# A change to a kernel

A Trainium2 kernel in raw Bass. Each change is traced through the code before it is run; then its result is given, and at the end why.

## The inputs

From the reference program:

~~~python
D_MODEL = 1024
BATCH = 1
SEQ = 512
DEPTH = 1
RET_HEADS = 4
RET_DK = 64
RET_DV = 128
RET_CHUNK = 128
NSA_HEADS = 8
NSA_GROUPS = 2
NSA_HPG = NSA_HEADS // NSA_GROUPS
NSA_DH = 64
CMP_LEN = 32
CMP_STRIDE = 16
CMP_HIDDEN = 128
SLC_LEN = 64
SLC_TOPK = 16
WIN = 512
NSA_QB = 64
D_FF = ((8 * D_MODEL + 3 * 256 - 1) // (3 * 256)) * 256
ROPE_THETA = 10000.0
EPS = 1e-6
NEG = -1e30
FORCE = 1e6
IN_SIZES = (RET_HEADS * RET_DK, RET_HEADS * RET_DK, RET_HEADS * RET_DV, RET_HEADS * RET_DV,
            NSA_HEADS * NSA_DH,
            NSA_GROUPS * NSA_DH, NSA_GROUPS * NSA_DH,
            NSA_GROUPS * NSA_DH, NSA_GROUPS * NSA_DH,
            NSA_GROUPS * NSA_DH, NSA_GROUPS * NSA_DH,
            3 * NSA_HEADS)
IN_COLS = sum(IN_SIZES)
IN_SPLITS = tuple(int(v) for v in np.cumsum(IN_SIZES)[:-1])
MIX_WIDTH = RET_HEADS * RET_DV + NSA_HEADS * NSA_DH
kernel_name = 'hybrid_retention_nsa_block'
_drawn_inputs = setup_inputs
def setup_inputs(seed: int = 0) -> dict:
    key = jax.random.key(seed)
    k = jax.random.split(key, 20)
    def nrm(kk, shape, s):
        return jax.random.normal(kk, shape, jnp.float32) * s
    L, D, DH = DEPTH, D_MODEL, NSA_DH
    return {
        'x': nrm(k[0], (BATCH, SEQ, D), 1.0),
        'c': nrm(k[1], (BATCH, D), 1.0),
        'ln_mix_g': 1.0 + nrm(k[2], (L, D), 0.02),
        'ln_ffn_g': 1.0 + nrm(k[3], (L, D), 0.02),
        'w_ada': nrm(k[4], (L, D, 6 * D), 0.5 * D ** -0.5),
        'b_ada': nrm(k[5], (L, 6 * D), 0.01),
        'w_in': nrm(k[6], (L, D, IN_COLS), D ** -0.5),
        'cmp_pe_k': nrm(k[7], (L, CMP_LEN, DH), 0.02),
        'cmp_w1_k': nrm(k[8], (L, CMP_LEN * DH, CMP_HIDDEN), (CMP_LEN * DH) ** -0.5),
        'cmp_w2_k': nrm(k[9], (L, CMP_HIDDEN, DH), CMP_HIDDEN ** -0.5),
        'cmp_pe_v': nrm(k[10], (L, CMP_LEN, DH), 0.02),
        'cmp_w1_v': nrm(k[11], (L, CMP_LEN * DH, CMP_HIDDEN), (CMP_LEN * DH) ** -0.5),
        'cmp_w2_v': nrm(k[12], (L, CMP_HIDDEN, DH), CMP_HIDDEN ** -0.5),
        'w_out': nrm(k[13], (L, MIX_WIDTH, D), MIX_WIDTH ** -0.5),
        'w_ff_gate': nrm(k[14], (L, D, D_FF), D ** -0.5),
        'w_ff_up': nrm(k[15], (L, D, D_FF), D ** -0.5),
        'w_ff_down': nrm(k[16], (L, D_FF, D), D_FF ** -0.5),
        'ln_final_g': 1.0 + nrm(k[17], (D,), 0.02),
    }
def setup_inputs(seed=0):
    import zlib
    import numpy as np
    out = dict(_drawn_inputs(seed))
    spreads = {}
    factors = {'ln_mix_g': 8.0,
     'ln_ffn_g': 8.0,
     'b_ada': 5.059,
     'cmp_pe_k': 8.0,
     'cmp_w1_k': 4.308,
     'cmp_w2_k': 4.128,
     'cmp_pe_v': 51.091,
     'ln_final_g': 8.009}
    for name, (base, spread) in spreads.items():
        noise = np.random.default_rng([zlib.crc32(name.encode()), seed]).standard_normal(out[name].shape)
        drawn = base * np.exp(spread * noise) if base else spread * noise
        out[name] = jnp.asarray(drawn.astype(out[name].dtype))
    for name, factor in factors.items():
        out[name] = (out[name] * factor).astype(out[name].dtype)
    return out
~~~

## The kernel

This version passes the check below. Parts that the changes do not touch are left out, as marked.

~~~python
from contextlib import ExitStack
import numpy as np
import concourse.bass as bass
from concourse import mybir
F32 = mybir.dt.float32
F32R = mybir.dt.float32r
ALU = mybir.AluOpType
ACT = mybir.ActivationFunctionType
AX = mybir.AxisListType
P = 128
T, D, DFF = 512, 1024, 2816
TT, KT, FT = T // P, D // P, DFF // P
RH, RDK, RDV = 4, 64, 128
NH, NG, HPG, DH = 8, 2, 4, 64
CL, CS, CHID = 32, 16, 128
NC = T // CS - CL // CS + 1
CP = 32
# ... lines 18 to 31 left out
U_IN, U_OUT, U_GU, U_DOWN = UPC * len(CHUNKS), KT, 2 * FT, FT
U0_OUT = U_IN
U0_GU = U0_OUT + U_OUT
U0_DOWN = U0_GU + U_GU
UNITS = U0_DOWN + U_DOWN
OUT_TAIL = KT // 2
DOWN_TAIL = 3
# ... lines 39 to 60 stand in the diff
ADA_START = 16
ADA_UNITS = 13
ADA_LAST = 5 * KT
ADA_FFN = U0_GU + 8
ADA_OPS = 2 * ADA_START
K_ID, K_MASK, K_ROPE, K_CMASK, K_VALID, K_CROPE = 0, 128, 256, 768, 896, 900
# ... lines 67 to 69 left out
def chunk_of(u):
    return (u % 2, u // 2) if u < 2 * UPC else divmod(u, UPC)
# ... lines 72 to 87 left out
def block_kernel(nc, x, c, ln_mix_g, ln_ffn_g, w_ada, b_ada, w_in, cmp_pe_k, cmp_w1_k, cmp_w2_k,
# ... lines 89 to 102 left out
    with ExitStack() as ctx:
        KB = 1024
        BASE = 16512
        def at(name, shape, dt, kb):
            return nc.alloc_sbuf_tensor_at(name, shape, dt, offset=BASE + int(kb * KB))
        small_at = [112 * KB + 4160]
        def small(name, shape, dt=F32):
            kb = small_at[0] / KB
            small_at[0] += (4 * int(np.prod(shape[1:])) + 31) // 32 * 32
            return at(name, shape, dt, kb)
# ... lines 113 to 124 left out
        R = 122
        xT = at("xT", [P, KT, T], F32, R)
        early = at("early", [P, EARLY, D], F32, R + 16)
        xs = at("xs", [P, TT, D], F32, R + 54)
        hf = at("hf", [P, 2, T], F32, R + 70)
        junk = at("junk", [P, D], F32, R + 74)
        QTh = at("QTh", [P, HPG, T], F32R, R)
# ... lines 132 to 138 stand in the diff
        rv = at("rv", [P, TT, RH * RDV], F32, R + 36.125)
        rg = at("rg", [P, TT, RH * RDV], F32, R + 44.125)
        stage = at("stage", [P, TT, 512], F32, R + 54)
        rot = at("rot", [P, TT, 512], F32, R + 62)
        rt = at("rt", [P, 2, 512], F32, R + 70)
        twice = at("twice", [P, TT, 2 * NG, 2, DH], F32, R + 74)
        PT = at("PT", [P, 2, NG, T], F32, R + 54)
        MB = at("MB", [P, 2, HPG, P], F32R, R + 62)
        mix = at("mix", [P, 2, D], F32, R + 66)
        decay = at("decay", [P, RH, T], F32, R + 74)
        hTf = at("hTf", [P, 2, KT, T], F32, 0)
        masks = at("masks", [P, T], F32, R + 82)
        sc = at("sc", [P, NH, CP], F32, 104)
        pc = at("pc", [P, NH, CP], F32, 105)
        pcT = at("pcT", [P, NG, P], F32, 106)
# ... lines 154 to 159 stand in the diff
        act = at("act", [P, FT, T], F32, R + 16)
        ah = at("ah", [P, SPLIT, T], F32R, R + 60)
        al = at("al", [P, SPLIT, T], F32R, R + 68)
        xb = at("xb", [P, 2, D], F32, R + 76)
        sg = at("sg", [P, 2, T], F32, R + 76)
        h2 = at("h2", [P, 2, 4, P], F32, 108)
        BD = small("BD", [P, NG, HPG * DH])
        w2 = small("w2", [P, 2, DH])
        identR = small("identR", [P, P], F32R)
        maskR = small("maskR", [P, P], F32R)
        KCh = small("KCh", [P, NG, CP], F32R)
        KCl = small("KCl", [P, NG, CP], F32R)
        rows = at("rows", [P, P], F32, 108)
        cols = small("cols", [P, 88])
        cs = small("cs", [P, KT])
        mods = small("mods", [P, 4, KT])
        crow = at("crow", [KT, P], F32, R + 53.25)
        ones = at("ones", [P, P], F32, R + 52.125)
        onesR = at("onesR", [P, P], F32R, R + 53.25)
        ssq = small("ssq", [P, TT])
        part = small("part", [P, 3])
# ... lines 181 to 187 stand in the diff
        pbias = small("pbias", [P, 2])
        assert small_at[0] <= 122 * KB, small_at[0] / KB
        kcr = at("kcr", [CP, P], F32, R + 52.625)
        ident = cst[:, K_ID:K_ID + P]
        def ats(i, p):
# ... lines 193 to 198 stand in the diff
        def sem(name):
            return ctx.enter_context(nc.semaphore(name))
        raw_in = [sem(f"raw_in{i}") for i in range(RAW)]
        early_in = [sem(f"early_in{i}") for i in range(EARLY)]
        rows_in, biases_in, ident_in, const_in, w1_in, w2_in = sem("rows_in"), sem("biases_in"), sem("ident_in"), sem("const_in"), sem("w1_in"), sem("w2_in")
        bias1_in, bias2_in = sem("bias1_in"), sem("bias2_in")
        gfin_in, decay_in = sem("gfin_in"), sem("decay_in")
        x_in = [sem(f"x_in{t}") for t in range(TT)]
        xagain_in = sem("xagain_in")
        out_done = [sem(f"out_done{t}") for t in range(TT)]
        w_hi, w_lo, w_lo2, unit_used, ada_used = sem("w_hi"), sem("w_lo"), sem("w_lo2"), sem("unit_used"), sem("ada_used")
        ones_set, rowsT, cols_ok, c_silu, mod_sum, mod_read = (sem(n) for n in ("ones_set", "rowsT", "cols_ok", "c_silu", "mod_sum", "mod_read"))
        w_scaled = sem("w_scaled")
        h2b_ok, sqv_done = sem("h2b_ok"), sem("sqv_done")
        h_full = sem("h_full")
        sq_done, xn_done, xT_ps, xT_ok, h_hi, h_lo = (sem(n) for n in ("sq_done", "xn_done", "xT_ps", "xT_ok", "h_hi", "h_lo"))
        proj_ev, roped, rotT, rot_hi, rot_lo = (sem(n) for n in ("proj_ev", "roped", "rotT", "rot_hi", "rot_lo"))
        pe_cols, pairs_ps, pairs_ok, mlp1, mlp1_bias, mlp1_silu, mlp2, kc_rot, bd_ok, kcT, kcT_hi, kcT_lo = (
            sem(n) for n in ("pe_cols", "pairs_ps", "pairs_ok", "mlp1", "mlp1_bias", "mlp1_silu", "mlp2", "kc_rot", "bd_ok", "kcT", "kcT_hi", "kcT_lo"))
        rg_ok = sem("rg_ok")
# ... lines 219 to 225 stand in the diff
        o_ps, x1_ok, sq2, xb_ok, xbT, h2_ok, h2_hi, h2_lo = (sem(n) for n in ("o_ps", "x1_ok", "sq2", "xb_ok", "xbT", "h2_ok", "h2_hi", "h2_lo"))
        gate_ps, up_ps, sg_ok, act_ok, a_hi, a_lo, a_used = (sem(n) for n in ("gate_ps", "up_ps", "sg_ok", "act_ok", "a_hi", "a_lo", "a_used"))
        d_ps, x2_ok, sq3, y_ok, y_high = (sem(n) for n in ("d_ps", "x2_ok", "sq3", "y_ok", "y_high"))
        gates_ok = sem("gates_ok")
        xn_done2 = sem("xn_done2")
        c_in, cT = sem("c_in"), sem("cT")
        y_ps, y_scaled = sem("y_ps"), sem("y_scaled")
        dve_step = sem("dve_step")
        block = ctx.enter_context(nc.Block())
        def unit(u):
            if u < U0_OUT:
# ... lines 237 to 241 left out
            if u < U0_GU:
                k = u - U0_OUT
                return w_out[k * P:(k + 1) * P, :], lambda s: s
            if u < U0_DOWN:
                f, up = divmod(u - U0_GU, 2)
                w = w_ff_up if up else w_ff_gate
                return (w[:, f * P:(f + 1) * P].rearrange("(k p) n -> p k n", p=P),
                        lambda s: s.rearrange("p (k n) -> p k n", k=KT))
            f = u - U0_DOWN
            return w_ff_down[f * P:(f + 1) * P, :], lambda s: s
# ... lines 252 to 257 stand in the diff
            if t < TT - 1:
                return ps[:, 4 + t, 0:P], ps[:, 4 + t, P:280]
            return ps[:, 4, 280:280 + P], ps[:, 5, 280:432]
        def piece_count(t, n):
            return 2 * t + n + 1
        def split(u, n):
            if U0_OUT + KT - OUT_TAIL <= u < U0_GU:
                k = u - U0_OUT - KT + OUT_TAIL
                return wxh[:, k, 0:n], wxl[:, k, 0:n]
            return wh[:, u % SPLIT, 0:n], wl[:, u % SPLIT, 0:n]
        def wait_low(engine, u):
            if u < U0_GU:
                engine.wait_ge(w_lo, u + 1)
            else:
                engine.wait_ge(w_lo2, u - U0_GU + 1)
# ... lines 273 to 275 left out
        def _(sp):
            def refill(n):
                if n >= RAW:
                    kind, j = ring[n - RAW]
                    if kind == "w":
                        wait_low(sp, j)
                    else:
                        sp.wait_ge(ada_used, ada_ops(j))
                kind, j = ring[n]
                slot = n % RAW
                if kind == "w":
                    src, view = unit(j)
                    sp.dma_start(view(raw[:, slot, :]), src).then_inc(raw_in[slot], 16)
                else:
                    g, k = divmod(j, KT)
                    col = ADA[g] * D
                    sp.dma_start(raw[:, slot, :], w_ada[k * P:(k + 1) * P, col:col + D]).then_inc(raw_in[slot], 16)
            def load_early(j):
                if j >= EARLY:
                    sp.wait_ge(ada_used, ada_ops(j - EARLY))
# ... lines 296 to 300 left out
            sp.dma_start(crow[:, :], c.rearrange("(r n) -> r n", n=P)).then_inc(c_in, 16)
            sp.dma_start(cst[:, 0:P], consts[:, 0:P]).then_inc(ident_in, 16)
            for t in range(TT):
                sp.dma_start(xs[:, t, :], x[t * P:(t + 1) * P, :]).then_inc(x_in[t], 16)
            for kind, j in items:
# ... lines 306 to 308 left out
                if (kind, j) == ("w", 2):
                    sp.dma_start(cst[:, P:K_N], consts[:, P:K_N]).then_inc(const_in, 16)
                if kind == "w" and j in (9, 11):
                    sp.wait_ge(ada_used, ADA_OPS)
                    i = (j - 9) // 2
                    sp.dma_start(w1[:, i, :, :], (cmp_w1_k, cmp_w1_v)[i].rearrange("(j p) n -> p j n", p=P)).then_inc(w1_in, 16)
                if (kind, j) == ("w", 14):
                    sp.dma_start(masks[:, :], consts[:, K_N:K_N + T]).then_inc(masks_in, 16)
                if (kind, j) == ("w", U0_OUT):
                    sp.wait_ge(pairs_ps, 2 * NG)
                    sp.dma_start(decay[:, :, :], decays).then_inc(decay_in, 16)
                if (kind, j) == ("w", U0_GU + 38):
                    sp.wait_ge(mod_read, 10)
                    sp.dma_start(gfin[:, :], ln_final_g.partition_broadcast(P)).then_inc(gfin_in, 16)
                if (kind, j) == ("w", U0_GU - 1):
                    sp.wait_ge(st_ps, NG * STEPS)
                    sp.wait_ge(cs_ps, TT)
                    for t in range(TT):
                        sp.dma_start(x1[:, t, :], x[t * P:(t + 1) * P, :]).then_inc(xagain_in, 16)
                refill(ring.index((kind, j)))
            for t in range(TT):
                sp.wait_ge(y_ok, t + 1)
                sp.dma_start(out[t * P:(t + 1) * P, 0:HALF], xb[:, t % 2, 0:HALF]).then_inc(out_done[t], 16)
            for t in range(TT):
                sp.wait_ge(out_done[t], 32)
        @block.gpsimd
        def _(pool):
            pool.memset(rows[:, :], 0.0).then_inc(ones_set, 1)
            pool.memset(ones[:, :], 1.0).then_inc(ones_set, 1)
# ... lines 338 to 343 left out
            for dst, pe_ in ((56, cmp_pe_k), (72, cmp_pe_v)):
                pool.dma_start(rows[dst:dst + CL // 2, :].rearrange("j (l d) -> j l d", d=DH),
# ... lines 346 to 352 left out
                pool.tensor_tensor(lo, raw[:, slot, 0:n], hi.bitcast(F32), ALU.subtract).then_inc(w_lo2, 1)
            def power(n, buf):
                pool.wait_ge(var_ok, n)
                pool.tensor_tensor(buf, buf, expo[:, 0:buf.shape[1]], ALU.pow).then_inc(rstd_ok, 1)
            pool.wait_ge(ones_set, 4)
# ... lines 358 to 370 stand in the diff
                        power(N_X1 + t, rstd[:, t:t + 1])
                low(u)
            for t in range(TT):
                power(N_X2 + t, rstd[:, t:t + 1])
        @block.scalar
        def _(a):
            def wait_used(u):
                if u < U0_GU:
                    a.wait_ge(unit_used, u + 1)
                elif u < U0_DOWN:
                    f, up = divmod(u - U0_GU, 2)
# ... lines 382 to 384 left out
            def high(u):
# ... lines 386 to 392 left out
                if U0_OUT <= u < U0_GU or u >= U0_DOWN:
                    a.wait_ge(w_scaled, u - U0_OUT + 1 if u < U0_GU else U_OUT + u - U0_DOWN + 1)
                a.activation(split(u, n)[0], raw[:, slot, 0:n], ACT.Copy).then_inc(w_hi, 1)
# ... lines 396 to 409 left out
            a.activation(identR[:, :], ident, ACT.Copy).then_inc(consts_r, 1)
            a.wait_ge(rstd_ok, N_X)
            for t in (2, 3):
                a.activation(xs[:, t, :], xs[:, t, :], ACT.Copy, scale=rstd[:, t:t + 1]).then_inc(xn_done2, 1)
            def x_copy(k):
                a.wait_ge(xT_ps, k + 1)
                a.activation(xT[:, k, :], ps[:, k % 4, :], ACT.Copy).then_inc(xT_ok, 1)
# ... lines 417 to 422 left out
            for k in range(KT):
# ... lines 424 to 427 left out
                a.activation(hf[:, k % 2, :], xT[:, k, :], ACT.Identity, bias=mods[:, 1, k:k + 1],
                             scale=mods[:, 0, k:k + 1]).then_inc(h_full, 1)
                a.wait_ge(h_full, k + 1)
                a.activation(hTh[:, k, :], hf[:, k % 2, :], ACT.Copy).then_inc(h_hi, 1)
# ... lines 432 to 490 left out
            a.activation(maskR[:, :], cst[:, K_MASK:K_MASK + P], ACT.Copy).then_inc(consts_r, 1)
            a.wait_ge(ones_set, 2)
            a.activation(onesR[:, :], ones[:, :], ACT.Copy).then_inc(consts_r, 1)
            def key_high():
                a.wait_ge(kcT, 1)
                for g in range(NG):
                    ins = a.activation(KCh[:, g, :], ps[:, 7, 0:CP], ACT.Copy, scale=cst[:, K_GROUP + g:K_GROUP + g + 1])
                ins.then_inc(kcT_hi, 1)
            def cmp_exp(i):
                a.wait_ge(c_pre, i + 1)
                a.activation(pc[:, :, :], sc[:, :, :], ACT.Exp, scale=-1.0).then_inc(c_exp, 1)
            def cmp_copy(i):
                a.wait_ge(c_T, i + 1)
                a.activation(pcT[:, :, :], ps[:, 6, 0:2 * P].rearrange("p (g q) -> p g q", g=NG), ACT.Copy).then_inc(cT_ok, 1)
# ... lines 505 to 521 stand in the diff
                ins.then_inc(r_sq, 1)
            for v in range(U_IN):
                for ch in {7: [K_CMP], 8: [K_WIN], 12: [K_Q], 16: [K_RQK], 20: [K_RG]}.get(v, []):
                    evacuate(ch)
                if 2 * UPC <= v + 3 < U_IN:
# ... lines 527 to 531 left out
                if v == 15:
                    a.wait_ge(mlp1, 1)
                    hid = ps[:, 7, 0:2 * NG * CB].rearrange("p (i g n) -> p i g n", i=2, g=NG)
                    a.activation(pbias[:, :], hid[:, :, 0, CB - 1], ACT.Copy).then_inc(mlp1_bias, 1)
                    a.wait_ge(mlp1_bias, 1)
                    for kv in range(2):
                        ins = a.activation(hs[:, kv, :].rearrange("p (g n) -> p g n", g=NG), hid[:, kv, :, 0:CP], ACT.Silu,
# ... lines 539 to 543 left out
                    cmp_exp(0)
                if v == 22:
                    cmp_copy(0)
                if v == 23:
                    cmp_exp(1)
# ... lines 549 to 556 stand in the diff
                    cmp_copy(CT_AT[n])
                if n in SQ_AT:
                    ret_squares(SQ_AT[n])
                if n in M_AT:
# ... lines 561 to 566 stand in the diff
            for u in range(U0_OUT + SPLIT, U0_GU + SPLIT):
                high(u)
            def x1_square(t):
                a.wait_ge(x1_ok, t + 1)
                a.activation(xb[:, t % 2, :], x1[:, t, :], ACT.Square, accum_out=ssq[:, t:t + 1]).then_inc(sq2, 1)
            def modulate(t):
# ... lines 573 to 575 left out
                for k in range(4):
                    ins = a.activation(h2[:, 1, k, :], ps[:, 2 * t + 1, k * P:(k + 1) * P], ACT.Identity,
                                       bias=mods[:, 3, 4 + k:5 + k], scale=mods[:, 2, 4 + k:5 + k])
                ins.then_inc(h2b_ok, 1)
                a.wait_ge(h2b_ok, t + 1)
                a.activation(hTh[:, 4:8, t * P:(t + 1) * P], h2[:, 1], ACT.Copy).then_inc(h2_hi, 1)
                a.wait_ge(h2_ok, t + 1)
                a.activation(hTh[:, 0:4, t * P:(t + 1) * P], h2[:, 0], ACT.Copy).then_inc(h2_hi, 1)
# ... lines 584 to 588 left out
            def a_high(f):
# ... lines 590 to 592 left out
                a.activation(ah[:, f % SPLIT, :], act[:, f, :], ACT.Copy).then_inc(a_hi, 1)
# ... lines 594 to 605 left out
            def finish(t):
                a.wait_ge(y_scaled, piece_count(t, len(PIECES[t]) - 1))
                a.wait_ge(rstd_ok, N_X2 + t)
                a.activation(xb[:, t % 2, HALF:D], xb[:, t % 2, HALF:D], ACT.Copy, scale=rstd[:, t:t + 1]).then_inc(y_high, 1)
                a.wait_ge(y_high, t + 1)
                a.dma_start(out[t * P:(t + 1) * P, HALF:D], xb[:, t % 2, HALF:D]).then_inc(out_done[t], 16)
            for t in range(TT):
                for n, (c0, c1) in enumerate(PIECES[t]):
# ... lines 614 to 616 left out
                    a.activation(sqj[:, c0 % HALF:c0 % HALF + c1 - c0], x1[:, t, c0:c1], ACT.Square, accum_out=part[:, n:n + 1]).then_inc(sq3, 1)
# ... lines 618 to 621 left out
        def _(v_):
            d = v_
            steps = [0]
            def then(ins):
                steps[0] += 1
                ins.then_inc(dve_step, 1)
                d.wait_ge(dve_step, steps[0])
# ... lines 629 to 633 left out
            def ada_early(q, ops):
                for k in ops:
# ... lines 636 to 641 left out
                    if k == 0:
                        d.tensor_scalar(dst, src, cs[:, k:k + 1], None, ALU.mult).then_inc(ada_used, 1)
                    else:
                        d.wait_ge(ada_used, KT * q + k)
                        d.scalar_tensor_tensor(dst, src, cs[:, k:k + 1], dst, ALU.mult, ALU.add).then_inc(ada_used, 1)
            def ada(j):
# ... lines 648 to 655 left out
                if k == 0:
                    d.tensor_scalar(dst, raw[:, slot, :], cs[:, k:k + 1], None, ALU.mult).then_inc(ada_used, 1)
                else:
                    d.wait_ge(ada_used, ada_ops(j) - 1)
                    d.scalar_tensor_tensor(dst, raw[:, slot, :], cs[:, k:k + 1], dst, ALU.mult, ALU.add).then_inc(ada_used, 1)
            def mod_columns(n, i, c0, k0, k1, b_off, g_off):
                d.wait_ge(mod_sum, n)
                dst = mods[:, i, k0:k1]
                add = d.tensor_tensor(dst, ps[:, 7, c0:c0 + k1 - k0], cols[:, b_off + k0:b_off + k1], ALU.add)
# ... lines 665 to 673 left out
            d.tensor_scalar(rstd[:, :], ssq[:, :], 1.0 / D, EPS, ALU.mult, ALU.add).then_inc(var_ok, 1)
# ... lines 675 to 681 left out
            for t in range(TT // 2):
                d.tensor_scalar(xs[:, t, :], xs[:, t, :], rstd[:, t:t + 1], None, ALU.mult).then_inc(xn_done, 1)
            def mod_rows(n, ga, half, bank=7):
# ... lines 685 to 687 left out
                d.tensor_tensor(h, ps[:, bank, :], h, ALU.add).then_inc(mod_read, 1)
# ... lines 689 to 706 left out
            def scale_unit(u):
# ... lines 708 to 714 left out
                d.tensor_tensor(raw[:, slot, :], raw[:, slot, :], ga[:, :], ALU.mult).then_inc(w_scaled, 1)
# ... lines 716 to 725 left out
            def rope_chunk(r, tiles):
                for t in tiles:
# ... lines 728 to 733 left out
                    if r == 1:
# ... lines 735 to 737 left out
                        rotate(src, rope[:, t, :], NH, dst, lambda z: z.rearrange("p (g h) x -> p g h x", g=NG)).then_inc(roped, 1)
# ... lines 739 to 753 left out
            def compressed():
# ... lines 755 to 757 left out
                rotate(kc, cst[0:CP, K_CROPE:K_CROPE + P], NG, kcr[:, :].rearrange("p (g x) -> p g x", g=NG),
                       parts=CP).then_inc(kc_rot, 1)
# ... lines 760 to 766 left out
            def row_min(x, h):
                i = x // 2
                d.wait_ge(mx_ps, pair_count(x, HPG - 1 if i == 0 else h | 1 if i == 1 else h))
                w = (i + 1) * P
                c0 = h * w % T if i < 2 else 0
                for g in range(NG):
                    sp_ = ps[:, 4 + g, c0:c0 + w]
                    ins = d.tensor_tensor_reduce(out=sp_, in0=sp_, in1=masks[:, T - w:T], scale=1.0, scalar=3e38, op0=ALU.add, op1=ALU.min,
                                                 accum_out=mcol[:, x % 2, g * DH + h:g * DH + h + 1])
                ins.then_inc(mx_min, 1)
            def max_rows(x):
                d.wait_ge(mx_T, x + 1)
                d.tensor_tensor(MB[:, x % 2], ps[:, 4, 0:P].unsqueeze(1).broadcast_to([P, HPG, P]),
# ... lines 780 to 795 stand in the diff
                d.wait_ge(o_read, x + 1)
                d.wait_ge(c_mix, i + 1)
                y = mix[:, i % 2, 512:1024]
                d.tensor_tensor(y, y, tmpo[:, :], ALU.add).then_inc(b_mix, 1)
                d.wait_ge(b_mix, x + 1)
            def cmp_scores(i):
                d.wait_ge(cs_ps, i + 1)
                for g in range(NG):
                    ins = d.tensor_tensor(sc[:, g * HPG:(g + 1) * HPG, :],
                                          ps[:, 6, 0:2 * P].rearrange("p (h g n) -> p g h n", h=HPG, g=NG)[:, g],
                                          cmask[:, i, :].unsqueeze(1).broadcast_to([P, HPG, CP]), ALU.add)
                then(ins)
                then(d.tensor_reduce(mnc[:, :], sc[:, :, :], AX.X, ALU.min))
                d.tensor_tensor(sc[:, :, :], sc[:, :, :], mnc[:, :].unsqueeze(2).broadcast_to([P, NH, CP]), ALU.subtract).then_inc(c_pre, 1)
# ... lines 810 to 817 left out
            def cmp_out(i):
# ... lines 819 to 821 left out
                d.tensor_tensor(heads_view(mix[:, i % 2, 512:1024]), heads_view(ps[:, 7, :]),
                                mnc[:, :].unsqueeze(2).broadcast_to([P, NH, DH]), ALU.mult).then_inc(c_mix, 1)
            def ret_decay(i, p):
# ... lines 825 to 831 left out
                d.tensor_tensor(ats(i, p)[:, :, 0:i + 1], ps[:, 4:6, c0:c0 + w].rearrange("p a (j q) -> p a j q", q=P),
                                decay[:, 2 * p:2 * p + 2, (TT - 1 - i) * P:T].rearrange("p a (j q) -> p a j q", q=P),
                                ALU.mult).then_inc(r_dec, 1)
            def ret_var(i):
                d.wait_ge(r_sq, i + 1)
                d.tensor_scalar(yss[:, :], yss[:, :], 1.0 / RDV, EPS, ALU.mult, ALU.add).then_inc(var_ok, 1)
            def ret_norm(i):
                d.wait_ge(rstd_ok, N_RET + i)
                then(d.tensor_tensor(heads_view(tmpo[:, :], RH), heads_view(ps[:, 7, :], RH),
                                     yss[:, :].unsqueeze(2).broadcast_to([P, RH, RDV]), ALU.mult))
                d.scalar_tensor_tensor(mix[:, i % 2, 0:512], tmpo[:, :], 0.5, rg[:, i, :], ALU.mult, ALU.mult).then_inc(r_norm, 1)
# ... lines 843 to 847 left out
            def gate_out(t):
                d.wait_ge(proj_ev, TT * K_RG + t + 1)
                d.scalar_tensor_tensor(rg[:, t, :], rg[:, t, :], 1.0, ps[:, t, :], ALU.add, ALU.mult).then_inc(rg_ok, 1)
# ... lines 851 to 857 left out
            for v in range(U_IN):
# ... lines 859 to 878 left out
                if v == 9:
                    d.wait_ge(proj_ev, TT * (K_WIN + 1))
                    d.tensor_scalar(gates[:, :, :], gates[:, :, :], 0.5, 0.5, ALU.mult, ALU.add).then_inc(gates_ok, 1)
                if v == 18:
                    compressed()
                if v == 20:
                    key_low()
                    d.wait_ge(masks_in, 16)
                    d.wait_ge(mcol_set, 1)
# ... lines 888 to 909 left out
                    ada(j)
            row_min(3, 0)
            row_min(3, 1)
            cmp_gates(1)
# ... lines 914 to 927 stand in the diff
                    cmp_gates(CS_AT[n - 1])
                if n in CO_AT:
                    cmp_out(CO_AT[n])
                if n in RS_AT:
                    ret_decay(*RS_AT[n])
                if n in SQ_AT:
                    ret_var(SQ_AT[n])
                if n in NORM_AT:
                    ret_norm(NORM_AT[n])
                if n in M_AT:
                    mix_low(M_AT[n])
                if n - 1 in OUT_AT:
# ... lines 940 to 945 stand in the diff
                d.wait_ge(xagain_in, 16 * TT)
                d.tensor_tensor(x1[:, t, :], ps[:, 2 * t:2 * t + 2, :].rearrange("p b n -> p (b n)"), x1[:, t, :], ALU.add).then_inc(x1_ok, 1)
            def variance(t):
                d.wait_ge(sq2, t + 1)
                d.tensor_scalar(rstd[:, t:t + 1], ssq[:, t:t + 1], 1.0 / D, EPS, ALU.mult, ALU.add).then_inc(var_ok, 1)
            def normed(t):
                d.wait_ge(rstd_ok, N_X1 + t)
                d.tensor_scalar(xb[:, t % 2, :], x1[:, t, :], rstd[:, t:t + 1], None, ALU.mult).then_inc(xb_ok, 1)
# ... lines 954 to 989 left out
            for f in range(FT):
                d.wait_ge(sg_ok, f + 1)
                d.wait_ge(up_ps, f + 1)
                d.tensor_tensor(act[:, f, :], ps[:, 2 * (f % 2) + 1, :], sg[:, f % 2, :], ALU.mult).then_inc(act_ok, 1)
# ... lines 994 to 1010 left out
            def take(t, n):
                c0, c1 = PIECES[t][n]
                d.wait_ge(y_ps, 2 * t + c0 // HALF + 1)
                d.tensor_tensor(x1[:, t, c0:c1], ps[:, 2 * t + c0 // HALF, c0 % HALF:c0 % HALF + c1 - c0], x1[:, t, c0:c1],
                                ALU.add).then_inc(x2_ok, 1)
            def scale_final(t, n):
# ... lines 1017 to 1020 left out
                d.tensor_tensor(xb[:, t % 2, c0:c1], x1[:, t, c0:c1], gfin[:, c0:c1], ALU.mult).then_inc(y_scaled, 1)
# ... lines 1022 to 1027 left out
            def finish(t):
                d.wait_ge(rstd_ok, N_X2 + t)
                d.wait_ge(y_scaled, piece_count(t, 0))
                d.tensor_scalar(xb[:, t % 2, 0:HALF], xb[:, t % 2, 0:HALF], rstd[:, t:t + 1], None, ALU.mult).then_inc(y_ok, 1)
# ... lines 1032 to 1047 left out
        def _(pe):
            mm = pe.matmul
# ... lines 1050 to 1055 left out
            pe.transpose(ps[:, 5, 0:KT], crow[:, :], ident[0:KT, 0:KT]).then_inc(cT, 1)
            pe.wait_ge(rows_in, 16 * 2)
            pe.wait_ge(biases_in, 16 * 4)
            pe.transpose(ps[:, 4, 0:P], rows[:, :], ident).then_inc(rowsT, 1)
# ... lines 1060 to 1080 left out
            def sum_rows(g, half, bank=7):
                pe.wait_ge(ada_used, ada_ops(KT * (g + 1) - 1))
                src = acc2 if g == 5 else acc[:, g % 2, :]
                mm(ps[:, bank, :], ones[:, :], src[:, half * 512:(half + 1) * 512], start=True, stop=True).then_inc(mod_sum, 1)
# ... lines 1085 to 1123 left out
            def max_transpose(x):
                maxima_free()
                issued["block"] += 1
                pe.transpose(ps[:, 4, 0:P], mcol[:, x % 2, :], ident).then_inc(mx_T, 1)
            def scores(n):
                x, j = step(n)
                i, b = divmod(x, 2)
                if n:
                    pe.wait_ge(p_exp, NG * n)
# ... lines 1133 to 1146 left out
                for g, r_ in enumerate(groups):
                    mm(o[g], KTh[r_, b, ks], QTl[r_, :, qs], start=False, stop=False)
                for g, r_ in enumerate(groups):
                    mm(o[g], KTl[r_, b, ks], QTh[r_, :, qs], start=False, stop=False)
                pe.wait_ge(mb_ok, x + 1)
                for g, r_ in enumerate(groups):
                    ins = mm(o[g], onesR[r_, :], MB[r_, x % 2], start=False, stop=ahead or not masked)
                    if ahead or not masked:
                        ins.then_inc(st_ps, 1)
                if masked and not ahead:
                    for g in range(NG):
                        mm(o[g], maskR[:, :], eye, start=False, stop=True).then_inc(st_ps, 1)
            def values(n):
# ... lines 1160 to 1175 stand in the diff
                elif i == 1:
                    pe.wait_ge(cT_ok, 1)
                else:
                    pe.wait_ge(mix_lo, i - 1)
                qs = slice(i * P, (i + 1) * P)
                for h in range(HPG):
                    ins = product(ps[:, 6, h * NG * CP:(h + 1) * NG * CP], QTh[:, h, qs], QTl[:, h, qs],
                                  KCh[:, :, :].rearrange("p g n -> p (g n)"), KCl[:, :, :].rearrange("p g n -> p (g n)"), True, True)
                ins.then_inc(cs_ps, 1)
            def cmp_transposes(i):
                pe.wait_ge(c_exp, i + 1)
                for g in range(NG):
                    ins = pe.transpose(ps[:, 6, g * P:(g + 1) * P], pc[:, g * HPG:(g + 1) * HPG, :], ident)
                ins.then_inc(c_T, 1)
            def cmp_values(i):
# ... lines 1191 to 1193 left out
                elif i == 1:
                    pe.wait_ge(c_mix, 1)
# ... lines 1196 to 1211 left out
            def ret_values(i, p):
                pe.wait_ge(r_dec, 2 * i + p + 1)
                pe.wait_ge(proj_ev, TT * K_RV + (1 if i == 0 else TT))
                if p == 0 and i == 0:
                    pe.wait_ge(c_mix, 2)
# ... lines 1217 to 1224 left out
            def mix_transposes(i):
                pe.wait_ge(b_mix, 2 * (i + 1))
                pe.wait_ge(r_norm, i + 1)
                if i < TT - 1:
                    pe.wait_ge(c_mix, i + 2)
# ... lines 1230 to 1233 left out
            for v in range(U_IN):
# ... lines 1235 to 1311 left out
                if v == 19:
                    pe.wait_ge(kc_rot, 1)
                    pe.wait_ge(mod_read, 8)
                    pe.transpose(ps[:, 7, 0:CP], kcr[:, :], ident[0:CP, 0:CP]).then_inc(kcT, 1)
# ... lines 1316 to 1336 left out
            def half_rows(n):
                for x, h in PAIR_AT.get(n, []):
                    pair(x, h)
                if n in RS_AT:
                    ret_scores(*RS_AT[n])
            for n in range(SLOTS):
                if n % 2 == 0 and n // 2 < STEPS:
                    scores(n // 2)
# ... lines 1345 to 1350 stand in the diff
                    cmp_scores(CS_AT[n])
                if n in CT_AT:
                    cmp_transposes(CT_AT[n])
                if n in CO_AT:
                    cmp_values(CO_AT[n])
                for i, p in RV_AT.get(n, []):
                    ret_values(i, p)
                if n in M_AT:
                    mix_transposes(M_AT[n])
# ... lines 1360 to 1362 left out
                hi, lo = split(u, D)
                for b in range(2) if half is None else (half,):
                    cols_ = slice(b * 512, (b + 1) * 512)
                    ins = product(ps[:, 2 * t + b, :], stat[0], stat[1], hi[:, cols_], lo[:, cols_], first, last)
                return ins
# ... lines 1368 to 1389 stand in the diff
                pe.wait_ge(xb_ok, t + 1)
                for b in range(2):
                    for k in range(4):
                        ins = pe.transpose(ps[:, 2 * t + b, k * P:(k + 1) * P], xb[:, t % 2, (4 * b + k) * P:(4 * b + k + 1) * P], ident)
                    ins.then_inc(xbT, 1)
            wait_low(pe, U0_OUT + KT - 1)
            for t in range(TT):
                for k in range(KT - OUT_TAIL, KT):
                    ins = out_unit(t, k)
# ... lines 1399 to 1480 left out
def kernel(**inputs):
# ... lines 1482 to 1487 left out
    for name in _INS:
# ... lines 1489 to 1492 left out
        args.append(nc.dram_tensor(f"in_{name}", a.shape, _mybir.dt.from_np(a.dtype), kind="ExternalInput").ap())
    for name, a in zip(("consts", "decays"), shape_constants()):
        arrays[f"in_{name}"] = a
        args.append(nc.dram_tensor(f"in_{name}", a.shape, _mybir.dt.float32, kind="ExternalInput").ap())
    args.append(nc.dram_tensor("out_0", (T, D), _mybir.dt.float32, kind="ExternalOutput").ap())
# ... lines 1498 to 1500 left out
~~~

## The check

Each version is built for the chip and then run in the instruction-level simulator with its race detector on. The run must end, and the outputs must be finite and agree with the reference within bounds. A version can fail by a data race, a semaphore race, a deadlock, NaN or inf, wrong values, a read of memory that it has not written, or a refusal by the build. The simulator fills memory that was never written with NaN and refuses most reads of bytes that still belong to an earlier tile.

## Change 1, to the kernel above

~~~diff
--- before.py
+++ after.py
@@ -39,22 +39,27 @@
 HALF = D // 2
 PIECES = [[(0, HALF), (HALF, D)]] * (TT - 1) + [[(0, HALF), (HALF, 768), (768, D)]]
 SPLIT = 4
-DE = DH + 1
 GROUPS = 2 * TT
 STEP0 = [0, 1, 2, 4, 6, 9, 12, 16, 20]
 STEPS = STEP0[-1]
 PAIR_AT = {2: [(4, 0)], 4: [(4, 1)], 6: [(4, 2)], 7: [(4, 3)], 11: [(5, 0)], 12: [(5, 1)], 13: [(5, 2)], 14: [(5, 3)], 16: [(6, 0)], 17: [(6, 1)], 19: [(6, 2)], 21: [(6, 3)], 24: [(7, 0)], 26: [(7, 1)], 29: [(7, 2), (7, 3)]}
 MAX_AT = {0: 2, 2: 3, 9: 4, 15: 5, 22: 6, 30: 7}
-CS_AT = {9: 2, 21: 3}
-CT_AT = {13: 2, 23: 3}
-CO_AT = {0: 1, 16: 2, 25: 3}
-RS_AT = {8: (1, 0), 10: (1, 1), 18: (2, 0), 20: (2, 1), 27: (3, 0), 28: (3, 1)}
-RV_AT = {2: [(0, 0), (0, 1)], 10: [(1, 0)], 13: [(1, 1)], 19: [(2, 0)], 21: [(2, 1)], 29: [(3, 0)], 30: [(3, 1)]}
-SQ_AT = {3: 0, 13: 1, 21: 2, 30: 3}
-NORM_AT = {5: 0, 15: 1, 23: 2, 38: 3}
-M_AT = {7: 0, 17: 1, 27: 2}
+CS_AT = {14: 2, 24: 3}
+CT_AT = {16: 2, 27: 3}
+CO_AT = {0: 1, 19: 2, 30: 3}
+RS_AT = {10: (1, 0), 12: (1, 1), 20: (2, 0), 22: (2, 1), 28: (3, 0), 30: (3, 1)}
+RV_AT = {1: [(0, 0), (0, 1)], 13: [(1, 0)], 15: [(1, 1)], 23: [(2, 0)], 25: [(2, 1)], 32: [(3, 0)], 33: [(3, 1)]}
+SQ_AT = {5: 0, 15: 1, 25: 2, 34: 3}
+NORM_AT = {6: 0, 18: 1, 28: 2, 37: 3}
+M_AT = {11: 0, 21: 1, 31: 2}
 OUT_AT = {17: 0, 20: 1, 27: 2, 34: 3}
 SLOTS = 2 * (STEPS + 1)
+ENDS = STEP0[2::2]
+DEN_AT = {2 * e + 2: i for i, e in enumerate(ENDS)}
+DENT_AT = {2 * e + 3: i for i, e in enumerate(ENDS)}
+OT_AT = {2 * e + 4 + b: 2 * i + b for i, e in enumerate(ENDS) for b in range(2)}
+SUMMED = [n for x in range(2, GROUPS) for n in range(STEP0[x] + 1, STEP0[x + 1])]
+FILL = 3
 RAW = 7
 EARLY = 8
 ADA = [1, 0, 2, 4, 3, 5]
@@ -132,7 +137,8 @@
         QTl = at("QTl", [P, HPG, T], F32R, R + 8)
         KTh = at("KTh", [P, 2, T], F32R, R + 16)
         KTl = at("KTl", [P, 2, T], F32R, R + 20)
-        V = at("V", [P, TT, 2, NG, DE], F32, R + 24)
+        QTf = at("QTf", [P, 2, HPG, T], F32, R)
+        V = at("V", [P, TT, 2, NG, DH], F32, R + 24)
         rqT = at("rqT", [P, 2, T], F32, R + 28.125)
         rkT = at("rkT", [P, 2, T], F32, R + 32.125)
         w1 = at("w1", [P, 2, CL // 2, CHID], F32, R + 36.125)
@@ -154,6 +160,8 @@
         tmpo = at("tmpo", [P, T], F32, 107)
         sqj = at("sqj", [P, T], F32, 109)
         mcol = at("mcol", [P, 2, P], F32, 111)
+        OT = at("OT", [P, 2, T], F32, 40)
+        denR = sqj
         wxh = at("wxh", [P, OUT_TAIL, D], F32R, R + 16)
         wxl = at("wxl", [P, OUT_TAIL, D], F32R, R + 32)
         x1 = at("x1", [P, TT, D], F32, R)
@@ -181,7 +189,7 @@
         rstd = small("rstd", [P, TT])
         expo = small("expo", [P, TT])
         gates = small("gates", [P, TT, 3 * NH])
-        rgt = small("rgt", [P, NH])
+        rgt = small("rgt", [P, 2 * NH])
         mnc = small("mnc", [P, NH])
         yss = small("yss", [P, RH])
         hs = small("hs", [P, 2, 2 * CP])
@@ -193,6 +201,13 @@
             if i == 0:
                 return PT[:, 1, p, 0:2 * P].rearrange("p (a j q) -> p a j q", a=2, j=1)
             return hTf[:, p, :, (TT - 1) * P:T].rearrange("p (a j) q -> p a j q", a=2)
+        def sums(x):
+            i, b = divmod(x, 2)
+            if i < 2:
+                return hTf[:, b, :, 2 * P:3 * P].rearrange("p (g h) q -> p g h q", g=NG)
+            return QTf[:, b].rearrange("p h (t q) -> p t h q", q=P)[:, 0:NG]
+        def weights(n):
+            return sums(n) if n < 2 else PT[:, n % 2].rearrange("p g (h q) -> p g h q", h=HPG)
         rope = cst[:, K_ROPE:K_ROPE + TT * P].rearrange("p (t n) -> p t n", t=TT)
         cmask = cst[:, K_CMASK:K_CMASK + TT * CP].rearrange("p (t n) -> p t n", t=TT)
         ps = ctx.enter_context(nc.psum_tensor("ps", [P, 8, 512], F32))
@@ -219,7 +234,8 @@
         consts_r, var_ok, rstd_ok = sem("consts_r"), sem("var_ok"), sem("rstd_ok")
         N_X, N_RET, N_X1, N_X2 = 1, 2, 2 + TT, 2 + 2 * TT
         mx_ps, mx_min, mx_T, mb_ok, st_ps, p_exp, pv, o_read = (sem(n) for n in ("mx_ps", "mx_min", "mx_T", "mb_ok", "st_ps", "p_exp", "pv", "o_read"))
-        c_mix, b_mix, v_ones, mcol_set, masks_in = (sem(n) for n in ("c_mix", "b_mix", "v_ones", "mcol_set", "masks_in"))
+        c_mix, b_mix, mcol_set, masks_in = (sem(n) for n in ("c_mix", "b_mix", "mcol_set", "masks_in"))
+        p_sum, oT_ok, den_ps, den_ok, denT_ps, den_read, o_T = (sem(n) for n in ("p_sum", "oT_ok", "den_ps", "den_ok", "denT_ps", "den_read", "o_T"))
         cs_ps, c_pre, c_exp, c_den, c_T, cT_ok, c_o = (sem(n) for n in ("cs_ps", "c_pre", "c_exp", "c_den", "c_T", "cT_ok", "c_o"))
         r_s, r_dec, r_y, r_sq, r_norm = (sem(n) for n in ("r_s", "r_dec", "r_y", "r_sq", "r_norm"))
         mixT_ps, mix_hi, mix_lo = (sem(n) for n in ("mixT_ps", "mix_hi", "mix_lo"))
@@ -252,6 +268,8 @@
         def step(n):
             g = max(x for x in range(GROUPS) if STEP0[x] <= n)
             return g, n - STEP0[g]
+        def sum_count(n):
+            return SUMMED.index(n) + 1
         def pair_count(g, h):
             return HPG * g + h + 1
         def win_out(t):
@@ -358,13 +376,24 @@
             power(N_X, rstd[:, :])
             pool.dma_start(ga1[:, :], b_ada[2 * D:3 * D].partition_broadcast(P)).then_inc(bias1_in, 16)
             pool.wait_ge(ada_used, ADA_OPS)
-            pool.memset(V[:, :, :, :, DH:DE], 1.0).then_inc(v_ones, 1)
             pool.wait_ge(mlp1, 1)
             pool.dma_start(ga2[:, :], b_ada[5 * D:6 * D].partition_broadcast(P)).then_inc(bias2_in, 16)
             pool.wait_ge(mod_read, 7)
             pool.memset(mcol[:, :, :], 0.0).then_inc(mcol_set, 1)
-            for i in range(TT):
-                power(N_RET + i, yss[:, :])
+            def weight_sum(n):
+                x, j = step(n)
+                i, b = divmod(x, 2)
+                pool.wait_ge(p_exp, NG * (n + 1))
+                if j == 1:
+                    pool.wait_ge(den_ps, i)
+                else:
+                    pool.wait_ge(p_sum, sum_count(n) - 1)
+                pool.tensor_tensor(sums(x), weights(n - 1) if j == 1 else sums(x), weights(n), ALU.add).then_inc(p_sum, 1)
+            for n in range(SLOTS):
+                if n - 1 in SQ_AT:
+                    power(N_RET + SQ_AT[n - 1], yss[:, :])
+                if n % 2 == 0 and n // 2 in SUMMED:
+                    weight_sum(n // 2)
             for u in range(U0_GU, UNITS):
                 if u == U0_GU + SPLIT:
                     for t in range(TT):
@@ -505,17 +534,33 @@
             def exp(n):
                 for g in range(NG):
                     a.wait_ge(st_ps, NG * n + g + 1)
-                    if n == 1:
+                    if n == 3:
                         a.wait_ge(r_y, 2)
-                    if n >= 2:
+                    if n >= 4:
                         a.wait_ge(pv, n - 1)
-                    a.activation(PT[:, n % 2, g, :], ps[:, g, :], ACT.Exp, scale=-1.0).then_inc(p_exp, 1)
+                        a.wait_ge(p_sum, sum_count(n - 2 if n - 2 in SUMMED else n - 1))
+                    a.activation(weights(n)[:, g], ps[:, g, :].rearrange("p (h q) -> p h q", h=HPG), ACT.Exp, scale=-1.0).then_inc(p_exp, 1)
+            def out_copy(x):
+                a.wait_ge(pv, STEP0[x + 1])
+                if x >= 2:
+                    a.wait_ge(o_T, x - 1)
+                a.activation(OT[:, x % 2, :], ps[:, 2 + x % 2, :], ACT.Copy).then_inc(oT_ok, 1)
+            squared = [0]
+            def den_copy(i):
+                a.wait_ge(den_ps, i + 1)
+                if squared[0]:
+                    a.wait_ge(r_sq, squared[0])
+                a.activation(denR[:, :], ps[:, 3, :], ACT.Copy).then_inc(den_ok, 1)
+                squared.append(i)
             def mix_high(i):
                 a.wait_ge(mixT_ps, i + 1)
                 a.activation(hTh[:, :, i * P:(i + 1) * P], ps[:, 6:8, :].rearrange("p b (k q) -> p (b k) q", k=4),
                              ACT.Copy).then_inc(mix_hi, 1)
             def ret_squares(i):
                 a.wait_ge(r_y, 2 * (i + 1))
+                if len(squared) > 1:
+                    a.wait_ge(denT_ps, squared[-1] + 1)
+                squared[0] = i + 1
                 for h in range(RH):
                     ins = a.activation(sqj[:, h * P:(h + 1) * P], ps[:, 7, h * P:(h + 1) * P], ACT.Square,
                                        accum_out=yss[:, h:h + 1])
@@ -549,8 +594,12 @@
             evacuate(K_RV)
             cmp_copy(1)
             for n in range(SLOTS):
+                if n % 2 == 0 and n // 2 - 1 in STEP0[1:]:
+                    out_copy(STEP0.index(n // 2 - 1) - 1)
                 if n % 2 == 0 and n // 2 < STEPS:
                     exp(n // 2)
+                if n in DEN_AT:
+                    den_copy(DEN_AT[n])
                 if n - 1 in CS_AT:
                     cmp_exp(CS_AT[n - 1])
                 if n in CT_AT:
@@ -561,6 +610,8 @@
                     mix_high(M_AT[n])
                 if n in OUT_AT:
                     high(U0_OUT + OUT_AT[n])
+            out_copy(GROUPS - 1)
+            den_copy(TT - 1)
             mix_high(TT - 1)
             a.wait_ge(pv, STEPS)
             a.wait_ge(r_norm, TT)
@@ -780,16 +831,22 @@
                                 cst[:, K_SEL:K_SEL + HPG].unsqueeze(2).broadcast_to([P, HPG, P]), ALU.mult).then_inc(mb_ok, 1)
             def heads_view(ap, n=NH):
                 return ap.rearrange("p (h x) -> p h x", h=n)
+            def den_gates(i):
+                d.wait_ge(denT_ps, i + 1)
+                r = rgt[:, :].rearrange("p (c h) -> p c h", h=HPG)
+                den = ps[:, 3, :].rearrange("p (h c z) -> p c h z", h=HPG, z=CP)[:, :, :, 0]
+                ins = d.reciprocal(r, den)
+                ins.then_inc(den_read, 1)
+                d.wait_ge(den_read, i + 1)
+                then(d.tensor_tensor(rgt[:, :], rgt[:, :], gates[:, i, NH:3 * NH], ALU.mult))
             def add_branch(x):
-                i, b = divmod(x, 2)
-                d.wait_ge(pv, STEP0[x + 1])
-                o = ps[:, 2:4, 0:HPG * DE].rearrange("p g (h e) -> p g h e", e=DE)
-                r = rgt[:, :].rearrange("p (g h) -> p g h", g=NG)
-                then(d.reciprocal(r, o[:, :, :, DH]))
-                then(d.tensor_tensor(rgt[:, :], rgt[:, :], gates[:, i, (b + 1) * NH:(b + 2) * NH], ALU.mult))
+                b = x % 2
+                d.wait_ge(o_T, x + 1)
                 if x:
                     d.wait_ge(b_mix, x)
-                d.tensor_tensor(tmpo[:, :].rearrange("p (g h e) -> p g h e", g=NG, e=DH), o[:, :, :, 0:DH],
+                r = rgt[:, b * NH:(b + 1) * NH].rearrange("p (g h) -> p g h", g=NG)
+                d.tensor_tensor(tmpo[:, :].rearrange("p (g h e) -> p g h e", g=NG, e=DH),
+                                ps[:, 3, :].rearrange("p (h g e) -> p g h e", h=HPG, g=NG),
                                 r.unsqueeze(3).broadcast_to([P, NG, HPG, DH]), ALU.mult).then_inc(o_read, 1)
             def mix_branch(x):
                 i = x // 2
@@ -914,14 +971,16 @@
             row_min(3, 2)
             row_min(3, 3)
             for n in range(SLOTS):
-                if n % 2 and n // 2 in STEP0[1:]:
-                    add_branch(STEP0.index(n // 2) - 1)
+                if n in OT_AT:
+                    add_branch(OT_AT[n])
                 for x, h in PAIR_AT.get(n, []):
                     row_min(x, h)
                 if n in MAX_AT:
                     max_rows(MAX_AT[n])
-                if n % 2 and n // 2 in STEP0[1:]:
-                    mix_branch(STEP0.index(n // 2) - 1)
+                if n in OT_AT:
+                    mix_branch(OT_AT[n])
+                if n in DENT_AT:
+                    den_gates(DENT_AT[n])
                 if n in CS_AT:
                     cmp_scores(CS_AT[n])
                 if n - 1 in CS_AT:
@@ -940,6 +999,10 @@
                     low(U0_OUT + OUT_AT[n - 1])
                 if n + 1 in OUT_AT:
                     scale_unit(U0_OUT + OUT_AT[n + 1])
+            den_gates(TT - 1)
+            for x in (GROUPS - 2, GROUPS - 1):
+                add_branch(x)
+                mix_branch(x)
             mix_low(TT - 1)
             def residual(t):
                 d.wait_ge(d_ps, t + 1)
@@ -1160,16 +1223,42 @@
                 x, j = step(n)
                 i, b = divmod(x, 2)
                 if n == 0:
-                    pe.wait_ge(v_ones, 1)
                     pe.wait_ge(proj_ev, TT * (K_RV + 1))
-                if j == 0 and x:
+                if j == 0 and x >= 2:
+                    if b:
+                        pe.wait_ge(o_read, x - 1)
+                    else:
+                        pe.wait_ge(oT_ok, x - 1)
+                pe.wait_ge(p_exp, NG * (n + 1))
+                for g in range(NG):
+                    ins = mm(ps[g * DH:(g + 1) * DH, 2 + b, :].rearrange("p (h q) -> p h q", h=HPG), V[:, j, b, g, :], weights(n)[:, g],
+                             start=j == 0, stop=j == i)
+                ins.then_inc(pv, 1)
+            def den_sums(i):
+                pe.wait_ge(oT_ok, 2 * i + 2)
+                if i:
+                    pe.wait_ge(p_sum, sum_count(ENDS[i] - 1))
+                else:
+                    pe.wait_ge(p_exp, NG * 2)
+                for b in range(2):
+                    for g in range(NG):
+                        c = CP * (NG * b + g)
+                        ins = mm(ps[c:c + 1, 3, :].rearrange("p (h q) -> p h q", h=HPG), ones[:, 0:1], sums(2 * i + b)[:, g], start=True, stop=True)
+                ins.then_inc(den_ps, 1)
+            def den_transposes(i):
+                pe.wait_ge(den_ok, i + 1)
+                for h in range(HPG):
+                    ins = pe.transpose(ps[:, 3, h * P:(h + 1) * P], denR[:, h * P:(h + 1) * P], ident)
+                ins.then_inc(denT_ps, 1)
+            def out_transposes(x):
+                pe.wait_ge(oT_ok, x + 1)
+                if x % 2:
                     pe.wait_ge(o_read, x)
-                for g in range(NG):
-                    pe.wait_ge(p_exp, NG * n + g + 1)
-                    for h in range(HPG):
-                        ins = mm(ps[:, 2 + g, h * DE:(h + 1) * DE], PT[:, n % 2, g, h * P:(h + 1) * P], V[:, j, b, g, :],
-                                 start=j == 0 and h == 0, stop=j == i and h == HPG - 1)
-                ins.then_inc(pv, 1)
+                else:
+                    pe.wait_ge(den_read, x // 2 + 1)
+                for h in range(HPG):
+                    ins = pe.transpose(ps[:, 3, h * P:(h + 1) * P], OT[:, x % 2, h * P:(h + 1) * P], ident)
+                ins.then_inc(o_T, 1)
             def cmp_scores(i):
                 if i == 0:
                     pe.wait_ge(kcT_lo, 1)
@@ -1345,6 +1434,12 @@
                     half_rows(n)
                 if n % 2 and n >= 3:
                     values(n // 2 - 1)
+                if n in DEN_AT:
+                    den_sums(DEN_AT[n])
+                if n in DENT_AT:
+                    den_transposes(DENT_AT[n])
+                if n in OT_AT:
+                    out_transposes(OT_AT[n])
                 if n in MAX_AT:
                     max_transpose(MAX_AT[n])
                 if n in CS_AT:
@@ -1368,22 +1463,30 @@
             def out_unit(t, k):
                 tok = slice(t * P, (t + 1) * P)
                 return two_halves(t, U0_OUT + k, (hTh[:, k, tok], hTl[:, k, tok]), k == 0, k == KT - 1)
-            wait_low(pe, U0_OUT + 1)
+            wait_low(pe, U0_OUT + FILL - 1)
             pe.wait_ge(mix_lo, TT - 1)
             pe.wait_ge(p_exp, NG * STEPS)
             pe.wait_ge(mb_ok, GROUPS)
-            for k in range(2):
+            out_unit(0, 0)
+            den_sums(TT - 1)
+            out_unit(2, 0)
+            den_transposes(TT - 1)
+            out_unit(0, 1)
+            out_transposes(GROUPS - 2)
+            out_unit(2, 1)
+            out_transposes(GROUPS - 1)
+            for k in range(2, FILL):
                 for t in (0, 2):
                     out_unit(t, k)
             mix_transposes(TT - 1)
             pe.wait_ge(o_read, GROUPS)
-            out_unit(1, 0)
-            out_unit(1, 1)
+            for k in range(FILL):
+                out_unit(1, k)
             pe.wait_ge(mix_lo, TT)
             for k in range(KT - OUT_TAIL):
-                if k >= 2:
+                if k >= FILL:
                     wait_low(pe, U0_OUT + k)
-                for t in range(TT) if k >= 2 else (TT - 1,):
+                for t in range(TT) if k >= FILL else (TT - 1,):
                     ins = out_unit(t, k)
                 ins.then_inc(unit_used, 1)
             def h2_transposes(t):
~~~

### Trace

1. The diff, hunk by hunk.
 - Constants: `DE` goes, slot tables move, `ENDS`, `DEN_AT`, `DENT_AT`, `OT_AT`, `SUMMED`, `FILL = 3` appear.
 - Buffers: `V` shrinks to DH. `QTf` is an F32 view at `R` (16 KiB). `OT` sits at 40 KiB, `denR = sqj`, and `rgt` doubles.
 - Views `sums(x)` and `weights(n)` over `hTf`, `QTf` and `PT`.
 - Semaphores: `v_ones` goes; `p_sum, oT_ok, den_ps, den_ok, denT_ps, den_read, o_T` come.
 - Pool: the ones memset goes; `weight_sum` is added and interleaved with `power`.
 - ScalarE: `exp` gets a new target and waits; `out_copy` and `den_copy` are added; `ret_squares` gets a wait.
 - VectorE: `den_gates` and a new `add_branch`, rescheduled.
 - TensorE: transposed `values` in banks 2 and 3, `den_sums`, `den_transposes`, `out_transposes`, and a new tail.

2. Space. `small` starts at 118848, the limit is 124928, so 6080 bytes are available. BD 2048, w2 512, identR and maskR 1024, KCh and KCl 512, cols 352, cs 32, mods 128, ssq 32, part 32, rstd 32, expo 32, gates 384, rgt 64, mnc 32, yss 32, hs 512, pbias 32 make 5792. It fits as printed. The owner of 40 KiB is on left-out lines, so no finding rests on `OT`.

3. Slots. `STEP0[2::2]` = [2, 6, 12, 20]. `DEN_AT` = 6, 14, 26, 42; `DENT_AT` = 7, 15, 27, 43; `OT_AT` = 8, 9, 16, 17, 28, 29, 44, 45. `SLOTS` = 42, so the last set falls outside the loops, and each engine handles it explicitly afterwards. `SUMMED` = 3, 5, 7, 8, 10, 11, 13, 14, 15, 17, 18, 19.

4. Could `exp` overwrite weights still being summed? exp(4) overwrites weights(2); `n - 2 = 2` is not in `SUMMED`, so it waits for the count of 3, the sum that reads weights(2). exp(8) waits for sum 7, exp(14) for 13, exp(18) for 17. exp(5) waits for sum 3, which read weights(3). `pv >= n - 1` covers TensorE's reads. exp(3) writes `PT[:, 1]`, which holds `ats(0, p)`, and waits `r_y >= 2`. Closed by these waits.

5. Is bank 3 shared safely? values for x=3 waits `o_read >= 2`; den_sums(0) waits `oT_ok >= 2`; den_transposes waits `den_ok`; out_transposes(0) waits `den_read >= 1`; out_transposes(1) waits `o_read >= 1`. values of x=2 in bank 2 waits `oT_ok >= 1`. The outputs of `values` at partitions 0 and 64 cover different quadrants, so the two `start=True` groups keep separate bits, as the Trainium skill's PSUM page states. `den_sums` writes only partitions 0, 32, 64, 96. The full copy also reads the others, which hold finite output of the odd group, because only bits are cleared. Closed.

6. Layout. The transposed denominator of channel c = 2b+g is at column 128h + 32c, which `[:, :, :, 0]` picks; `rgt` index 8b+4g+h matches `gates[:, i, NH:3 * NH]`. `add_branch` reads h, g, e, matching OT's partition 64g+e. These agree.

7. Does the order deadlock? Slot 14: ScalarE runs out_copy(3) before exp(7); TensorE's den_sums(1) needs `oT_ok >= 4` and `p_sum >= 2`, the latter from Pool slot 10; Pool's sum 7 then needs `den_ps >= 2`. Slot 15: ret_squares(1) waits `denT_ps >= 2`, and den_transposes(1) precedes ret_values(1,1) on TensorE. Slot 26: den_copy(2) waits `r_sq >= 3`, from slot 25. The `squared` list is updated in emission order. ret_values(0,·) at slot 1 needs `c_mix >= 2`, from cmp_out(1) at slot 0. No cycle is visible.

8. Sum reuse. sum(3), sum(7), sum(13) and sum(17) wait `den_ps` of 1, 2, 3 and 3, so the sums of an earlier i are read first. For i<2 they lie in token block 2 of `hTf`; mix_high(2) follows den_sums(1) on TensorE through `mixT_ps`. For i>=2 they lie in blocks 0 and 1 of `QTh` and `QTl`. sum(7) waits `p_exp >= 16`, after scores of groups 0 to 3. Earlier tenants are finished.

9. Who is the next tenant of `QTf`? `x1 = at("x1", [P, TT, D], F32, R)` is 16 KiB at R, exactly `QTf`. SP writes it:
 `sp.wait_ge(st_ps, NG * STEPS)`, `sp.wait_ge(cs_ps, TT)`, then `sp.dma_start(x1[:, t, :], ...)`.
 The thresholds are 40 and 4. `st_ps` reaches 40 when scores(19) finishes, in slot 38; `cs_ps` reaches 4 in slot 24. These covered the reads of `QTh` and `QTl` by score matmuls, the former last users.

10. What touches the region after `st_ps` = 40? exp(19) starts only on that value. Pool's weight_sum(19) then waits `p_exp >= 40`, reads and writes `sums(7)` = `QTf[:, 1]`, blocks 0 and 1. den_sums(3) waits for `sum_count(19)` = 12 and reads `sums(6)` and `sums(7)`. All of this comes after the release of the DMA. `sums(6)` is 4 KiB of live data over R to R+8, `sums(7)` over R+8 to R+16; the four DMAs cover all of it.

11. Does an earlier SP wait order it? These DMAs come before `refill` of U0_GU-1. The refill before waits for the ring entry seven back, which is no later than unit U0_OUT-1, since U0_OUT+6 minus seven is that even with no ada unit between. That does not depend on `den_ps`. The waits on `pairs_ps` and `ada_used` do not either. The diff has no hunk in SP, and no `den_ps` or `p_sum` wait there. `residual` waits `xagain_in` afterwards, which orders the reader of x1, not its writer against Pool or TensorE. The DMA is therefore unordered with Pool's accesses and with TensorE's read.

12. A lesser point: in the printed lines add_branch(5) at slot 29 rewrites `tmpo` after ret_norm(2) read it at slot 28, with only VectorE's queue order between. The skill's VectorE page says the next op starts after the pipe empties; this is weaker.

13. Weighing: the missing order in steps 9 to 11 exists on every schedule, since the DMA's release precedes exp(19) itself. If the transfer lands early the denominators of token block 3 also become wrong, but the detector should name two unordered accesses first. The forecast is a data race on the bytes of `QTf` and `x1`.

Verdict before the run: it fails with a data race (chance of passing: 6 in 100).

### Result

The version deadlocked.

~~~text
DeadlockException: Deadlock detected!
simulate(): machine quiescent with 17 timeline(s) still parked — deadlock:
  Core 0: PE waits for DVE, DVE waits for PE.
  Core 0: PE is stuck at I-4189 (Matmult, kernel.py:1190): r_dec (Sem203) is 5 and must be >= 6. DVE I-2366 (TensorTensor, kernel.py:889) would add 1, but comes 2 instructions after I-2363, where DVE is stuck; 2 more instructions would add to it.
  Core 0: DVE is stuck at I-2363 (TensorTensor, kernel.py:830): mx_T (Sem178) is 6 and must be >= 7. PE I-4189 (Matmult, kernel.py:1190) would add 1, but PE is stuck at it; 1 more instruction would add to it.
  Core 0: SP is stuck at I-272 (EventSemaphore, just before kernel.py:345): st_ps (Sem180) is 24 and must be >= 40. PE I-4210 (Matmult, kernel.py:1216) would add 1, but comes 16 instructions after I-4189, where PE is stuck; 15 more instructions would add to it.
  Core 0: ACT is stuck at I-1126 (EventSemaphore, just before kernel.py:542): st_ps (Sem180) is 24 and must be >= 25. PE I-4210 (Matmult, kernel.py:1216) would add 1, but comes 16 instructions after
~~~

## Trying a fix

TensorE is stuck in `max_transpose(6)` (`mx_T` is 6, must be 7), needing `r_dec` 6. VectorE's `max_rows(6)` needs `mx_T` 7, and `ret_decay(2, 1)`, worth `r_dec` 2*2+1+1 = 6, is queued behind it. The new `RS_AT` puts (2, 1) at slot 22, which holds `MAX_AT` 6; TensorE issues `ret_scores` before the transpose, whose wait likely sits in `maxima_free`. SP and ScalarE only follow; the message is cut at ScalarE. Slot 30 repeats it with (3, 1), `r_dec` 8, and there `cmp_out(3)` also precedes `ret_decay`. So `ret_decay` must precede `max_rows`; moving `max_rows` down would leave slot 30 stuck. Steps 9 to 11 found another fault, hidden behind this one: the `x1` DMA needs a `den_ps` wait.

~~~diff
--- before.py
+++ after.py
@@ -342,4 +342,5 @@
                     sp.wait_ge(st_ps, NG * STEPS)
                     sp.wait_ge(cs_ps, TT)
+                    sp.wait_ge(den_ps, TT)
                     for t in range(TT):
                         sp.dma_start(x1[:, t, :], x[t * P:(t + 1) * P, :]).then_inc(xagain_in, 16)
@@ -976,4 +977,6 @@
                 for x, h in PAIR_AT.get(n, []):
                     row_min(x, h)
+                if n in RS_AT:
+                    ret_decay(*RS_AT[n])
                 if n in MAX_AT:
                     max_rows(MAX_AT[n])
@@ -988,6 +991,4 @@
                 if n in CO_AT:
                     cmp_out(CO_AT[n])
-                if n in RS_AT:
-                    ret_decay(*RS_AT[n])
                 if n in SQ_AT:
                     ret_var(SQ_AT[n])
~~~

`ret_decay` now follows TensorE's issue order, so slots 22 and 30 release `max_transpose`. `den_ps` of 4 follows the last pool sum and both reads of `QTf`; `den_sums(3)` needs only output units 0 to 2 by TensorE's own `wait_low`, loaded before SP waits, so no new cycle is visible. Risks are left-out waits inside `ret_decay`, unseen tenants of `OT`, and the `tmpo` reuse of step 12, all from slot 23 on untested. Passing is somewhat likelier than not. Chance of passing: 66 in 100.

The patched version passed the check.

The run confirms that both fixes together pass; neither fix was tested alone, and the patched version was not run on a chip. The reorder cures the deadlock and keeps the new tables. The SP wait takes away the overlap of the `x1` loads with the last sums, which was the race. Moving (2, 1) and (3, 1) off the `MAX_AT` slots is another possible cure, so "`ret_decay` must precede `max_rows`" holds only while these tables stay. "needs only output units 0 to 2" holds for TensorE's own `wait_low` alone: TensorE also waits for `mix_lo`, `p_exp` and `mb_ok` before it reaches `den_sums(3)`, which itself waits for `oT_ok` and `p_sum`. That `cmp_out(3)` would block rests on left-out lines.

## Why change 1 failed

Bank 4 is shared: `ret_decay` reads `ps[:, 4:6, ...]` and `max_transpose` writes `ps[:, 4, 0:P]`, so the write has to follow the read. Each queue is in order. Before the change `RS_AT` held slots 8, 10, 18, 20, 27 and 28, none in `MAX_AT`. The rule comes from the code's order and the message. A chip would hang too: the Trainium skill's hang page names unsatisfiable semaphore waits as a cause.

The trace in hindsight. Step 7 missed the deadlock. It closed with "No cycle is visible" after trying slots 14, 15, 26 and 1, though `RS_AT` was among the moved tables. Step 1 mentions the moved tables only in general, and no step set `RS_AT` against the unchanged `MAX_AT`.

The body of `maxima_free()` is not printed, but the message shows the transpose waiting on `r_dec`. Without that wait it could write bank 4 before `ret_decay` has read it; the offset `c0`, which decides whether the same columns are hit, is not printed.

Step 10 is slightly wrong: `exp(19)` begins its first group at `st_ps` 39. Step 13 repeats the slip when it says that the release precedes exp(19) itself. The conclusion about `p_exp` 40 stands.

The race of steps 9 to 11 follows from the code. No run reported it, because SP was still parked at `st_ps` 24 in the failing version. The patched version lacks it: `sp.wait_ge(den_ps, TT)` holds the `x1` loads until `den_sums(TT - 1)` has read the sums. Step 13 ranked that race first without checking that execution reaches it.

To carry over. When slot tables of an interleaved schedule are moved, take every pair of tables of which at least one moved and whose work waits on each other, through a shared buffer or a semaphore. Compare the order in which the engines issue that work before calling the schedule free of cycles; a slot that newly holds both is the first place to look.
